# A change to a kernel

A Trainium2 kernel in raw Bass. Each change is traced through the code before it is run; then its result is given, and at the end why.

## The inputs

From the reference program:

~~~python
D_MODEL = 1024
BATCH = 1
SEQ = 256
DEPTH = 1
GRID_W = 64
CTX_LEN = 256
RMS_EPS = 1e-6
SHORT_CONV = 3
D_HYENA = 512
HYENA_ORDER = 2
HYENA_EMB_BANDS = 16
HYENA_EMB_DIM = 1 + 2 * HYENA_EMB_BANDS
HYENA_FILTER_HIDDEN = 64
HYENA_DECAY_TARGET = 1e-2
HYENA_MIN_DECAY = math.log(HYENA_DECAY_TARGET) / 1.5
HYENA_MAX_DECAY = math.log(HYENA_DECAY_TARGET) / 0.3
MLSTM_HEADS = 4
MLSTM_HEAD_DIM = 128
D_MLSTM = MLSTM_HEADS * MLSTM_HEAD_DIM
MLSTM_CHUNK = 128
N_BRANCHES = 2
HY_COLS = (HYENA_ORDER + 1) * D_HYENA
ML_COLS = 4 * D_MLSTM
GATE_COLS = 4 * MLSTM_HEADS
MERGE_COLS = N_BRANCHES * D_MODEL
ML_START = HY_COLS
GATE_START = ML_START + ML_COLS
MERGE_START = GATE_START + GATE_COLS
D_IN_PROJ = MERGE_START + MERGE_COLS
N_EXPERTS = 16
EC_CAPACITY_FACTOR = 2
D_FF_EXPERT = 2 * D_MODEL
DEPTH_2 = 2
HEAD_DIM = 64
ATTN_GROUPS = ((128, 1), (512, 4), (2048, 16))
N_GROUPS = len(ATTN_GROUPS)
HEADS_PER_GROUP = 6
N_ATTN_HEADS = N_GROUPS * HEADS_PER_GROUP
def setup_inputs(seed=0):
    out = dict(first_inputs(seed))
    for name, value in second_inputs(seed + 1).items():
        if name != "x":
            out[name + "_2"] = value
    return out
def setup_inputs(seed=0):
    import zlib
    import numpy as np
    out = dict(_drawn_inputs(seed))
    spreads = {}
    factors = {'b_ada': 3.164,
     'norm_mix_g': 8.0,
     'norm_ffn_g': 38.953,
     'hy_f_b1': 8.0,
     'hy_f_w2': 2.803,
     'hy_f_b2': 7.081,
     'hy_f_w3': 2.897,
     'ml_norm_g': 64.0,
     'rel_bias_2': 8.0,
     'b_in_2': 8.0,
     'ctx': 8.0,
     'c_ctx': 8.0,
     'b_in': 4.856,
     'ml_conv': 8.0,
     'w_branch_ml': 2.889,
     'final_norm_g': 2.704}
    for name, (base, spread) in spreads.items():
        noise = np.random.default_rng([zlib.crc32(name.encode()), seed]).standard_normal(out[name].shape)
        drawn = base * np.exp(spread * noise) if base else spread * noise
        out[name] = __import__('jax').numpy.asarray(drawn.astype(out[name].dtype))
    for name, factor in factors.items():
        out[name] = (out[name] * factor).astype(out[name].dtype)
    return out
~~~

## The kernel

This version passes the check below. Parts that the changes do not touch are left out, as marked.

~~~python
from contextlib import ExitStack
import numpy as np
import concourse.bass as bass
from concourse import mybir
F32 = mybir.dt.float32
F32R = mybir.dt.float32r
ACT = mybir.ActivationFunctionType
ALU = mybir.AluOpType
AX = mybir.AxisListType
P = 128
T = 256
D = 1024
KD = D // P
DEPTH_2 = 2
RING = 4
# ... lines 16 to 18 left out
SLOT = 4096
# ... lines 20 to 24 left out
ML0, GATE0, MERGE0 = 1536, 3584, 3600
EXPERTS, CAP, FF = 16, 32, 2048
NFFT = 511
# ... lines 28 to 30 left out
HPG = AH // NG
# ... lines 32 to 45 left out
BY_DVE = 5
# ... lines 47 to 49 left out
    def add(self, name, n, engines="V"):
        self.first[name] = len(self.engine)
        for i in range(n):
            e = engines[i % len(engines)]
            self.per[e] += 1
            self.engine.append(e)
            self.count.append(self.per[e])
# ... lines 57 to 66 left out
    def at(self, name, i=0):
        return self.first[name] + i
# ... lines 69 to 76 left out
def layer_units(units, l):
# ... lines 78 to 118 left out
    norm_units(units, f"down{l}", f"xT{l + 1}" if l < DEPTH_2 - 1 else None, 2)
def plan_units():
    u = Units()
# ... lines 122 to 154 stand in the diff
    u.add("wcol", 1)
# ... lines 156 to 201 left out
def kernel_program(nc, a, k, out):
    U = plan_units()
    with ExitStack() as ctx:
        def sb(name, cols, rows=P):
            return ctx.enter_context(nc.sbuf_tensor(name + "_sb", [rows, cols], F32))
        def sem(name):
            return ctx.enter_context(nc.semaphore(name))
        bank = [ctx.enter_context(nc.psum_tensor(f"bank{i}", [P, 512], F32)) for i in range(8)]
        arena_r = {}
        with ExitStack() as places:
            def part_tensor(name, cols):
                return places.enter_context(nc.sbuf_tensor(name + "_parts", [P, cols], F32R))
            ring_r, hT_r, hT_low, at = part_tensor("ring", RING * SLOT), part_tensor("hT", KD * T), part_tensor("hT_low", KD * T), 0
# ... lines 215 to 219 left out
        ring = sb("ring", RING * SLOT)
# ... lines 221 to 232 left out
        rel_table = nc.dram_tensor("rel_table", (AH, P, 384), F32, kind="Internal").ap()
# ... lines 234 to 246 left out
        x3 = x[:].rearrange("p (t d) -> p t d", t=2)
# ... lines 248 to 252 left out
        adarows = [region(at, 4, 512) for at in (8192, 13312, 13312)]
        zhy = region(8192, 12, T)
        win = region(10240, 2, 512)
        w3 = region(11264, 2, 512)
# ... lines 257 to 259 left out
        ctxn = region(13312, 2, D)
# ... lines 261 to 267 left out
        vx = region(19472, 2, 4, 129)
        vc = region(20504, 2, 4, 129)
# ... lines 270 to 332 left out
        hTp = tuple(v.rearrange("p k t -> p (k t)").rearrange("p (k s t) -> p k s t", k=KD // 2, s=2)
                    for v in (hT_r[:].rearrange("p (k t) -> p k t", k=KD), parts(26752, KD)))
# ... lines 335 to 339 left out
        hx_pair = (hT_r[:].rearrange("p (k t) -> p k t", k=KD), hT_low[:].rearrange("p (k t) -> p k t", k=KD))
        modulated = region(17424, KD, T)
        hc_pair = (parts(15376, KD), parts(17424, KD))
# ... lines 343 to 385 left out
        late_loads = [
# ... lines 387 to 393 left out
        names = """x_landed ctx_landed pack_b_landed pack_ac_landed tables_landed filter_landed w3_landed
# ... lines 395 to 397 left out
            y_spec z_folded half_dft_landed merged_ready bc_diag dve_step act_step var_ready sqrt_ready unit_done freed_act
            freed_dve rel_saved rel_ready moe_landed xn2_ready x1_ready aff_ready rank_ready sel_ready
# ... lines 400 to 406 stand in the diff
        half_landed = [sem(f"half{i}_landed") for i in range(RING)]
        def w_cols(w, c0, width):
            v = w.rearrange("(k p) c -> p k c", p=P)[:, :, c0:c0 + width]
            h = v.shape[1] // 2
            return [((0, h * width), v[:, 0:h]), ((h * width, (v.shape[1] - h) * width), v[:, h:])]
# ... lines 412 to 415 left out
        w_in, w_ada = a["w_in"][0], a["w_ada"][0]
        slots = []
        S_ADA = {}
        def ada_slot(batch, i):
            S_ADA[batch, i] = len(slots)
            slots.append((w_cols(w_ada, 512 * (4 * batch + i), 512), U.at(f"ada{batch}.{i}")))
        split_slots = []
        def split_slot(v, unit, i):
            h = v.shape[1] // 2
            size = h * v.shape[2]
# ... lines 426 to 429 left out
        def in_slots(c0, *last):
            first = len(slots)
            for i, (unit, j) in enumerate(last):
                split_slot(by_k(w_in)[:, :, c0 + 256 * i:c0 + 256 * i + 256], unit, j)
            return first
# ... lines 435 to 448 stand in the diff
            S_HY.append(in_slots(512 * i, (f"hy{i}", 0), (f"hy{i}", 1)))
            ada_slot(2, i)
        S_O = in_slots(ML0 + 1536, ("o", 0), ("o", 1))
# ... lines 452 to 480 left out
        def add_half(key, src, unit, part=False):
# ... lines 482 to 529 left out
        def half(n, t=ring):
            o, (kk, c) = ((N_POST + n) % RING) * SLOT, halves[n][1]
            return tuple(t[:, b:b + kk * c].rearrange("p (k c) -> p k c", k=kk) for b in (o, o + HALF))
        def slot(n, *dims):
            o = (n % RING) * SLOT
            v = ring[:, o:o + int(np.prod(dims))]
            return v.rearrange("p (k c) -> p k c", k=dims[0])
        def part(n, hi, t=ring_r):
            if n >= N_PRE:
                o = (17424, 11264)[hi] + HALF * (n - N_PRE)
                v = arena[:, o:o + HALF] if t is not ring_r else arena_r[11264][:, o - 11264:o - 11264 + HALF]
                return v.rearrange("p (k c) -> p k c", k=4)
            nk = slots[n][0][0][1].shape[1] * 2
            o = (n % RING) * SLOT + HALF * hi
            return t[:, o:o + HALF].rearrange("p (k c) -> p k c", k=nk)
        def arrived(eng, n):
            eng.wait_ge(landed[n % RING], 32 * (n // RING + 1))
        result_bank = (4, 1, 2, 3)
        freed = {"A": s["freed_act"], "V": s["freed_dve"]}
        def wait_emptied(eng, name, n=None):
            last = {}
            i0 = U.first[name]
# ... lines 552 to 561 left out
        def _(sp):
            def load(n, parts):
                for (off, size), src in parts:
                    o = (n % RING) * SLOT + off
                    dst = ring[:, o:o + size]
                    if len(src.shape) == 3:
                        dst = dst.rearrange("p (k c) -> p k c", k=src.shape[1])
                    sp.dma_start(dst, src).then_inc(landed[n % RING], 16)
            def expert_load(e, c, place=None, halved=False):
                place = c if place is None else place
                n = 2 if c < 8 else 4
                src = E2[e, c - 8] if c >= 8 else (E1, E3)[c // 4][e, :, 2 * (c % 4):2 * (c % 4) + 2]
                if halved:
                    dst = expert_slot(place, n)
                    sp.dma_start(dst[:, 0:n // 2], src[:, 0:n // 2]).then_inc(expert_landed[place % XRING], 16)
                    sp.dma_start(dst[:, n // 2:n], src[:, n // 2:n]).then_inc(s["last_half_landed"], 16)
                    return
# ... lines 579 to 584 stand in the diff
                        sp.wait_ge(s["unit_done"], U.at("bc5", 1) + 1)
                        for h in range(2):
                            sp.dma_start(part(N_PRE + h, 0, arena),
                                         by_k(a["w_out"][0])[:, 4 * h:4 * h + 4, 512:D]).then_inc(s["out_landed"], 16)
                    if n in (RING + 1, RING + 2):
# ... lines 590 to 608 stand in the diff
            def first_load(j, landed, parts=(0, 1)):
                for q in parts:
                    sp.dma_start(first_place[j][q], E1[0, :, 2 * j + q]).then_inc(landed, 16)
            first_load(2, s["extra2_landed"])
            sp.wait_ge(s["unit_done"], U.at("brh1") + 1)
            expert_load(0, 0, place_of(0))
            sp.wait_ge(s["unit_done"], U.at("brh3") + 1)
# ... lines 616 to 619 left out
            sp.wait_ge(s["unit_done"], U.at("out1", 1) + 1)
            for j in (5, 6):
                expert_load(0, j, place_of(j))
            sp.wait_ge(s["unit_done"], U.at("out1.last") + 1)
            for j in (7, 8, 9):
                expert_load(0, j, place_of(j))
            sp.wait_ge(s["unit_done"], U.at("route") + 1)
# ... lines 627 to 637 left out
            for n, (src, _, _, _) in enumerate(halves):
# ... lines 639 to 645 left out
                for l in range(DEPTH_2):
# ... lines 647 to 653 left out
                    if 1 <= i <= 3:
                        h = HPG * (i - 1)
                        src = bass.AP(rel_table.tensor, 127 + h * P * 384, [[383, P], [P * 384, HPG], [1, T]])
                        sp.dma_start(relB[:, h:h + HPG], src).then_inc(s["lay_landed"], 16)
                    if i == 4:
                        src = bass.AP(a["b_in_2"].tensor, l * IN2 + V_R, [[0, P], [0, 2], [1, 2048]])
# ... lines 660 to 666 left out
                    if n == half_at["ff", l] + RING:
                        for dst, w in ((ln2[:, 0], "ln2_g_2"), (ln2[:, 1], "ln2_b_2")):
                            sp.dma_start(dst, spread_row(a[w], l * D, D)).then_inc(s["ln2_landed"], 16)
            for i in range(4):
                t, h = divmod(i, 2)
                sp.wait_ge(s["y_ready"], i + 1)
                sp.dma_start(out[0, t * P:(t + 1) * P, 512 * h:512 * h + 512],
                             x3[:, t, 512 * h:512 * h + 512]).then_inc(s["out_saved"], 16)
# ... lines 675 to 677 left out
        def _(pool):
# ... lines 679 to 685 left out
            for dst, src in pack_ac_loads:
# ... lines 687 to 697 stand in the diff
                    pool.wait_ge(s["pre_hi"], m + 1)
                    low, high, raw = (v.rearrange("p k c -> p (k c)") for v in (part(n, 0), part(n, 1), part(n, 0, ring)))
                    for q in range(4):
                        c = slice(512 * q, 512 * q + 512)
# ... lines 702 to 708 stand in the diff
                             (fnorm, spread_row(a["final_norm_g"], 0, D))):
                g.dma_start(dst, src).then_inc(s["moe_landed"], 16)
            low_parts(in_mixer, len(split_slots))
            for n in range(len(halves)):
                pool.wait_ge(s["hi_ready"], n + 1)
                low, high = half(n, ring_r)
                if n == 1:
                    for q in range(4):
                        g.tensor_tensor(low[:, q], half(n)[0][:, q], high[:, q].bitcast(F32), ALU.subtract).then_inc(s["first_lo"], 1)
# ... lines 718 to 720 left out
                g.tensor_tensor(low, half(n)[0], high.bitcast(F32), ALU.subtract).then_inc(s["lo_ready"], 1)
        @block.scalar
        def _(act):
# ... lines 724 to 729 left out
            def take(name, i=0):
                u = U.at(name, i)
                assert U.engine[u] == "A", name
                act.wait_ge(s["unit_done"], u + 1)
                return bank[u % 8]
            def give(ins):
                ins.then_inc(s["freed_act"], 1)
            def root(k, dst, src):
                act.wait_ge(s["var_ready"], k)
                A.activation(dst, src, ACT.Sqrt).then_inc(s["sqrt_ready"], 1)
# ... lines 740 to 751 left out
            def ada_row(batch, i):
                b = take(f"ada{batch}.{i}")
# ... lines 754 to 772 stand in the diff
                assert split_slots[m] == n
                cast[0] += 1
                if n < N_PRE:
                    arrived(act, n)
# ... lines 777 to 782 stand in the diff
                    if U.engine[U.at(name, i)] == "A":
# ... lines 784 to 790 left out
            act.wait_ge(s["m_ready"], 1)
# ... lines 792 to 807 stand in the diff
                        high_part(second)
# ... lines 809 to 816 left out
            def silu_conv(k, dst):
                act.wait_ge(s["conv_done"], k + 1)
                A.activation(dst, dst, ACT.Silu).then_inc(s["qk_ready"], 1)
            raw("kx", 2, 16, 0)
            act.wait_ge(s["x_split"], 1)
# ... lines 822 to 831 stand in the diff
            silu_conv(0, kT[:, 0:2])
# ... lines 833 to 837 left out
            raw("q0", 1, 12, 4)
            act.wait_ge(s["softplus_arg"], 1)
# ... lines 840 to 845 stand in the diff
# ... lines 846 to 1075 left out
        def _(dve):
# ... lines 1077 to 1082 left out
            def take(name, i=0):
                u = U.at(name, i)
                assert U.engine[u] == "V", name
                dve.wait_ge(s["unit_done"], u + 1)
                return bank[u % 8]
            def give(ins):
                ins.then_inc(s["freed_dve"], 1)
            def tt(o, i0, i1, op=ALU.mult):
                return V.tensor_tensor(o, i0, i1, op)
# ... lines 1092 to 1122 left out
            def mean_square(src3, t0, n):
                for t in range(n):
                    for h in range(2):
                        ins = V.bn_stats(bn[:, t0 + t, h], src3[:, t, h * 512:(h + 1) * 512])
                    link(ins)
                    link(V.bn_aggr(sm[:, 16 + 2 * (t0 + t):18 + 2 * (t0 + t)], bn[:, t0 + t].rearrange("p h c -> p (h c)")))
# ... lines 1129 to 1131 left out
            def spectrum(name, j, i):
                o, f, q = i // 4, (i // 2) % 2, i % 2
                give(V.tensor_scalar(filtK[:, o, q, f], take(name, j)[:], dftw[:, f:f + 1], None, ALU.mult))
            def ada_row(batch, i):
                b = take(f"ada{batch}.{i}")
                if batch:
                    dve.wait_ge(s["unit_done"], U.at(f"adacol{batch - 1}", 3 if batch > 1 else 0) + 1)
                give(V.tensor_copy(adarows[batch][:, i], b[:]))
# ... lines 1140 to 1166 left out
            dve.sem_inc(s["rel_ready"], 1)
# ... lines 1168 to 1174 stand in the diff
                    b = take(f"adacol{batch}", i)[:].rearrange("p (c g s) -> p c s g", c=4, g=4)[:, :, 0:2]
# ... lines 1176 to 1192 left out
            for d in range(BY_DVE):
                V.tensor_scalar(modulated[:, d], modulated[:, d], gcol[:, d:d + 1], adaT[:, d, 0:1],
# ... lines 1195 to 1201 stand in the diff
                        b = take(name, i)
                        for j in range(2):
                            d = 2 * i + j
# ... lines 1205 to 1210 stand in the diff
            dve.sem_inc(s["ctx_var"], 1)
            dve.wait_ge(s["ctx_sqrt"], 1)
            link(V.reciprocal(sm[:, 14:16], sm[:, 10:12]))
# ... lines 1214 to 1221 stand in the diff
                dve.wait_ge(s["freed_act"], U.count[last_unit])
                src = praw[:, k % 4]
# ... lines 1224 to 1230 left out
                for j in range(2):
# ... lines 1232 to 1235 left out
                    if j == 0:
# ... lines 1237 to 1250 stand in the diff
            for name, dst in (("vx", vx), ("vc", vc)):
# ... lines 1252 to 1267 left out
            link(tt(gl_pair[1], gl[:, 0:96], gl_pair[0].bitcast(F32), ALU.subtract))
            dve.sem_inc(s["lf_ready"], 1)
# ... lines 1270 to 1276 stand in the diff
            link(V.tensor_reduce(rsm[:, 0:2], rw(1).rearrange("p (d t) -> p d t", d=2), AX.X, ALU.max))
            link(V.tensor_scalar(rsm[:, 0:2], rsm[:, 0:2], 0.0, None, ALU.max))
            link(V.tensor_scalar(rsm[:, 2:4], rsm[:, 0:2], -1.0, None, ALU.mult))
            link(tt(rsm[:, 4:5], rsm[:, 0:1], rw(0)[:, T - 1:T], ALU.subtract))
            link(tt(rsm[:, 5:6], rsm[:, 1:2], rw(0)[:, T:T + 1], ALU.subtract))
# ... lines 1282 to 1287 stand in the diff
                                      rw(3)[:, 2 * T - 1:T - 1:-1], rsm[:, 5:6], ALU.max, ALU.max))
            link(tt(rw(2), rw(2), rw(4), ALU.subtract))
# ... lines 1290 to 1449 left out
            dve.sem_inc(s["router_scaled"], 1)
# ... lines 1451 to 1480 left out
            dve.sem_inc(s["soft_arg"], 1)
# ... lines 1482 to 1639 left out
            def split(pair, i, b):
                link(V.tensor_copy(flat(pair[0], i), b[:]))
                give(tt(flat(pair[1], i), b[:], flat(pair[0], i).bitcast(F32), ALU.subtract))
# ... lines 1643 to 1808 left out
        def _(pe):
            M = nc.tensor
            def open_unit(name, i=0):
                u = U.at(name, i)
                if u >= 8:
                    v = u - 8
                    pe.wait_ge(freed[U.engine[v]], U.count[v])
                return bank[u % 8]
            def close(ins):
                ins.then_inc(s["unit_done"], 1)
            def mm(o, l, r, first=True, last=True):
# ... lines 1820 to 1833 stand in the diff
                high, low = part(n, 1), part(n, 0)
                for j in range(2):
# ... lines 1836 to 1840 left out
                    if j == 0:
                        pe.wait_ge(s["pre_lo"], split_slots.index(n) + 1)
# ... lines 1843 to 1845 left out
            def split_N(name, i, n0, pair, t, made=None, between=None):
# ... lines 1847 to 1872 left out
            def ada_product(batch, i):
                arrived(pe, S_ADA[batch, i])
                w = slot(S_ADA[batch, i], 8, 512)
                b = open_unit(f"ada{batch}.{i}")
                for q in range(2):
                    for g in range(4):
                        ins = mm(b[32 * g:32 * g + 32, :], sTad[:, 2 * g + q], w[:, 2 * g + q], q == 0, q == 1)
                close(ins)
# ... lines 1881 to 1898 left out
            def spectrum(name, j, i):
                o, f, q = i // 4, (i // 2) % 2, i % 2
                b = open_unit(name, j)
                for t in range(2):
                    ins = mm(b[:], dft[:, q, t, f * P:(f + 1) * P], filt[:, t, o, q], t == 0, t == 1)
                close(ins)
            def keep_clock(b, n):
                for i in range(n):
                    mm(b[:, 0:P], ident[:], ident[:])
# ... lines 1908 to 1919 left out
            def ada_slab(b, i):
                arrived(pe, i)
                w = slot(i, 2, 2048)
                for q in range(2):
                    for g in range(4):
                        ins = mm(b[32 * g:32 * g + 32, :], sTad[:, 2 * i + q], w[:, q, 512 * g:512 * g + 512],
                                 i < 2 and q == 0, i in (0, 3) and q == 1)
# ... lines 1927 to 1937 stand in the diff
# ... lines 1938 to 1941 left out
# ... lines 1942 to 1959 stand in the diff
                ins = tr(b[:, c * P:(c + 1) * P], adarows[0][:, 0, c * P:(c + 1) * P])
# ... lines 1961 to 2008 stand in the diff
# ... lines 2009 to 2016 left out
            pe.wait_ge(s["late_landed"], 16 * len(late_loads))
            b = open_unit("mgate")
            for i in range(4):
# ... lines 2020 to 2026 stand in the diff
            for name, i in (("crow", 1), ("xrow", 0)):
# ... lines 2028 to 2035 left out
                for d in range(2):
# ... lines 2037 to 2039 left out
                    for t in range(2):
                        for z in range(2):
# ... lines 2042 to 2047 stand in the diff
# ... lines 2048 to 2222 left out
            def expert(e, pair, second, last=False):
# ... lines 2224 to 2286 left out
                if last:
# ... lines 2288 to 2290 left out
                    for q in range(2):
                        for h in range(2):
                            ins = scatter(1, 2 * h + q, bank[6 + h][:, q * T:(q + 1) * T], q == 1)
                        if q == 0:
                            ins.then_inc(s["unit_done"], 1)
                            pe.wait_ge(s["unit_done"], U.at("result", 1) + 1)
# ... lines 2297 to 2305 left out
            with pe.Fori(2, EXPERTS - 2, 2) as e:
                expert(e, e, 0)
# ... lines 2308 to 2313 stand in the diff
                return high, low
            def mm3(o, lhs, rhs, first, last):
                mm(o, lhs[0], rhs[0], first, False)
                mm(o, lhs[0], rhs[1], False, False)
                return mm(o, lhs[1], rhs[0], False, last)
            def both(pair, *at):
                return tuple(v[at] for v in pair)
            def tokens(q, t):
# ... lines 2322 to 2336 stand in the diff
            def cols_T(o, n, c, xT, nk):
                w = weights(n)
# ... lines 2339 to 2354 left out
            def first_chunk_N(name, n, turned, count):
                for t in range(2):
                    b = open_unit(name, t)
                    for q in range(KD):
                        if t == 0 and q == 6:
                            turn_x(turned, 1, count)
                        if q % 4 == 0:
                            wait_emptied(pe, f"{turned}.{t}", q // 4 + 1)
# ... lines 2363 to 2369 left out
            def chunk_N(name, i0, n, width, xT, made=None):
                banks = [open_unit(name, i0 + t) for t in range(2)]
# ... lines 2372 to 2386 stand in the diff
                        ins.then_inc(s["slots_used"], 1)
            for l in range(DEPTH_2):
# ... lines 2389 to 2414 left out
                for j in range(HPG):
# ... lines 2416 to 2418 left out
                    def pair_scores():
                        pair = (j, j + 1)
# ... lines 2421 to 2560 left out
    half = np.outer(np.arange(P) + 0.5, n) * (2 * np.pi / NFFT)
    half = np.stack([np.cos(half), np.sin(half)])
# ... lines 2563 to 2567 left out
    tt = np.linspace(0.0, 1.0, T, dtype=f)[:, None]
# ... lines 2569 to 2573 left out
    win = np.exp(-tt * deltas).astype(f)
# ... lines 2575 to 2657 left out
~~~

## The check

Each version is built for the chip and then run in the instruction-level simulator with its race detector on. The run must end, and the outputs must be finite and agree with the reference within bounds. A version can fail by a data race, a semaphore race, a deadlock, NaN or inf, wrong values, a read of memory that it has not written, or a refusal by the build. The simulator fills memory that was never written with NaN and refuses most reads of bytes that still belong to an earlier tile.

## Change 1, to the kernel above

~~~diff
--- before.py
+++ after.py
@@ -122,33 +122,33 @@
     u.add("pack_b", 1)
     u.add("sin1", 1)
     u.add("sin2", 1)
-    u.add("ada0.0", 1, "A")
     u.add("filt0", 4)
     u.add("filt1", 4)
+    u.add("ada0.0", 1, "A")
     u.add("hx", 4, "A")
     u.add("pack_ac", 1)
     u.add("reltab", 1)
-    u.add("spec0", 5, "AV")
+    u.add("spec0", 4, "AV")
     u.add("ada0.1", 1)
-    u.add("spec5", 1)
+    u.add("spec4", 1)
     u.add("adacol0", 1)
     u.add("unused", 5)
-    u.add("spec6", 2, "AV")
+    u.add("spec5", 3, "AV")
     u.add("kx", 2, "A")
     u.add("hc", 4, "AV")
+    u.add("vx", 2)
     u.add("kc", 2, "A")
-    u.add("ada1.0", 1, "A")
-    u.add("vx", 2)
     u.add("vc", 2)
     u.add("mgT", 1)
     u.add("q0", 1, "A")
     u.add("mgate", 1)
     u.add("q1", 1, "A")
+    u.add("ada1.0", 1, "A")
     u.add("ada1.1", 1)
     u.add("ada1.2", 1, "A")
-    u.add("ada1.3", 1)
     u.add("crow", 2)
     u.add("xrow", 2)
+    u.add("ada1.3", 1)
     u.add("hy0", 2, "A")
     u.add("adacol1", 4)
     u.add("ada2.0", 1, "A")
@@ -400,7 +400,7 @@
             row_masked row_spread rows_gathered rows_copied gathered slots_used xg_copied xg_scaled sg_copied hact a_read hT_evac
             sgT_evac y_evac x_summed scat_done acc_done lay_landed vr_landed ln1_landed ln2_landed extra2_landed extra3_landed hi_ready
             lo_ready first_lo x_hi out_saved y_ready exp_done x_done yr_ready sc_ready
-            soft_arg sg_turned hT_turned aff_exp router_scaled x_mod_act x_mod_dve slab_used key_landed sums_inverted vb_landed last_half_landed spared folded diag_ready tri_rounded""".split()
+            soft_arg sg_turned hT_turned aff_exp router_scaled x_mod_act x_mod_dve slab_used sums_inverted vb_landed last_half_landed spared folded diag_ready tri_rounded""".split()
         s = {n: sem(n) for n in names}
         landed = [sem(f"slot{i}_landed") for i in range(RING)]
         expert_landed = [sem(f"expert{i}_landed") for i in range(XRING)]
@@ -435,14 +435,12 @@
         for i in range(4):
             slots.append(([((2048 * q, 2048), w_ada.rearrange("(k p) c -> p k c", p=P)[:, 2 * i + q, 0:2048]) for q in range(2)],
                           U.at(f"ada0.{min(i, 1)}")))
-        S_KC = len(slots)
-        slots.append((w_cols(w_in, ML0 + 512, 512), U.at("kc", 1)))
-        ada_slot(1, 0)
+        S_K = in_slots(ML0 + 512, ("kc", 0), ("kc", 1))
         S_V = len(slots)
         for h in range(2):
             split_slot(by_k(w_in)[:, 4 * h:4 * h + 4, ML0 + 1024:ML0 + 1536], "vc", 1)
         S_Q = in_slots(ML0, ("q0", 0), ("q1", 0))
-        for i in range(1, 4):
+        for i in range(4):
             ada_slot(1, i)
         S_HY = []
         for i in range(3):
@@ -579,6 +577,9 @@
                 sp.dma_start(expert_slot(place, n), src).then_inc(expert_landed[place % XRING], 16)
             sp.dma_start(ident[:], k["ident"]).then_inc(s["pack_b_landed"], 16)
             sp.dma_start(colB[0:80], a["pack_b"]).then_inc(s["pack_b_landed"], 16)
+            sp.dma_start(w3.rearrange("p o c -> p (o c)"), a["pack_w3"]).then_inc(s["w3_landed"], 16)
+            sp.dma_start(x3, a["x"][0].rearrange("(t p) d -> p t d", p=P)).then_inc(s["x_landed"], 16)
+            sp.dma_start(win.rearrange("p t c -> p (t c)"), k["win"]).then_inc(s["win_landed"], 16)
             for n, (parts, last) in enumerate(slots):
                 if n >= RING:
                     if n == S_OUT:
@@ -590,19 +591,10 @@
                         sp.wait_ge(s["slab_used"], n - RING)
                     else:
                         sp.wait_ge(s["unit_done"], slots[n - RING][1] + 1)
-                if n == S_KC:
-                    (off, size), src = parts[0]
-                    dst = ring[:, (n % RING) * SLOT + off:(n % RING) * SLOT + off + size]
-                    sp.dma_start(dst.rearrange("p (k c) -> p k c", k=src.shape[1]), src).then_inc(s["key_landed"], 16)
-                    sp.sem_inc(landed[n % RING], 16)
-                load(n, parts[1:] if n == S_KC else parts)
-                if n == 0:
-                    sp.dma_start(w3.rearrange("p o c -> p (o c)"), a["pack_w3"]).then_inc(s["w3_landed"], 16)
-                    sp.dma_start(x3, a["x"][0].rearrange("(t p) d -> p t d", p=P)).then_inc(s["x_landed"], 16)
-                    sp.dma_start(win.rearrange("p t c -> p (t c)"), k["win"]).then_inc(s["win_landed"], 16)
+                load(n, parts)
                 if n == 1:
                     sp.dma_start(dft.rearrange("p a b c -> p (a b c)"), k["dft"]).then_inc(s["tables_landed"], 16)
-                if n == S_KC:
+                if n == S_K + 1:
                     sp.dma_start(ctxn, a["ctx"][0].rearrange("(t p) d -> p t d", p=P)).then_inc(s["ctx_landed"], 16)
             wait_emptied(sp, "hT")
             sp.wait_ge(s["unit_done"], U.at("uf1", 3) + 1)
@@ -687,11 +679,6 @@
                 g.dma_start(dst, src).then_inc(s["pack_ac_landed"], 16)
             for dst, src in small_loads:
                 g.dma_start(dst, src).then_inc(s["small_landed"], 16)
-            pool.wait_ge(s["unit_done"], U.at("spec5") + 1)
-            for dst, src in late_loads:
-                g.dma_start(dst, src).then_inc(s["late_landed"], 16)
-            g.memset(vx[:, :, :, 128:129], 1.0)
-            g.memset(vc[:, :, :, 128:129], 1.0).then_inc(s["vaug_ones"], 1)
             def low_parts(m0, m1):
                 for m in range(m0, m1):
                     n = split_slots[m]
@@ -702,7 +689,13 @@
                         ins = g.tensor_tensor(low[:, c], raw[:, c], high[:, c].bitcast(F32), ALU.subtract)
                     ins.then_inc(s["pre_lo"], 1)
             in_mixer = split_slots.index(S_BR)
-            low_parts(0, in_mixer)
+            low_parts(0, 1)
+            pool.wait_ge(s["unit_done"], U.at("spec4") + 1)
+            for dst, src in late_loads:
+                g.dma_start(dst, src).then_inc(s["late_landed"], 16)
+            g.memset(vx[:, :, :, 128:129], 1.0)
+            g.memset(vc[:, :, :, 128:129], 1.0).then_inc(s["vaug_ones"], 1)
+            low_parts(1, in_mixer)
             pool.wait_ge(s["unit_done"], U.at("num3.1") + 1)
             for dst, src in ((ltmask.rearrange("p t s -> p (t s)"), k["ltmask"]), (iota, k["iota"]),
                              (w_router, a["w_router"][0].rearrange("(p k) c -> p k c", p=P)),
@@ -754,19 +747,17 @@
                 if batch:
                     act.wait_ge(s["unit_done"], U.at(f"adacol{batch - 1}", 3 if batch > 1 else 0) + 1)
                 give(A.copy(adarows[batch][:, i], b[:]))
-            give(A.copy(adarows[0][:, 1], take("ada0.0")[:]))
             root(1, sm[:, 8:10], sm[:, 4:6])
             act.wait_ge(s["x_inverse"], 1)
             for t in range(2):
                 ins = A.activation(xn[:, t], x3[:, t], ACT.Identity, scale=sm[:, 12 + t:13 + t])
             ins.then_inc(s["x_norm"], 1)
+            give(A.copy(adarows[0][:, 1], take("ada0.0")[:]))
             for i in range(4):
                 give(A.copy(modulated[:, 2 * i:2 * i + 2].rearrange("p k t -> p (k t)"), take("hx", i)[:]))
             def spectrum(name, j, i):
                 o, f, q = i // 4, (i // 2) % 2, i % 2
                 give(A.activation(filtK[:, o, q, f], take(name, j)[:], ACT.Identity, scale=dftw[:, f:f + 1]))
-            for i in (0, 2, 4):
-                spectrum("spec0", i, i)
             cast = [0]
             def high_part(n):
                 m = cast[0]
@@ -777,6 +768,10 @@
                 else:
                     act.wait_ge(s["out_landed"], 32)
                 A.copy(part(n, 1), part(n, 0, ring if n < N_PRE else arena)).then_inc(s["pre_hi"], 1)
+            spectrum("spec0", 0, 0)
+            spectrum("spec0", 2, 2)
+            high_part(S_K)
+            high_part(S_K + 1)
             def modulate(name, dst3, g0, src, sh0=0):
                 act.wait_ge(s["m_ready"], 2)
                 for i in range(4):
@@ -792,16 +787,18 @@
             for d in range(BY_DVE, KD):
                 A.activation(modulated[:, d], modulated[:, d], ACT.Identity, scale=gcol[:, d:d + 1],
                              bias=adaT[:, d, 0:1]).then_inc(s["x_mod_act"], 1)
-            spectrum("spec6", 0, 6)
             act.wait_ge(s["x_mod_act"], KD - BY_DVE)
             act.wait_ge(s["x_mod_dve"], BY_DVE)
             A.copy(hx_pair[0], modulated).then_inc(s["x_high"], 1)
-            act.wait_ge(s["unit_done"], U.at("spec6", 1) + 1)
+            spectrum("spec5", 0, 5)
+            spectrum("spec5", 2, 7)
             act.dma_start(arena[:, 24616:25640], k["half_dft"]).then_inc(s["half_dft_landed"], 16)
             act.wait_ge(s["rel_ready"], 1)
             act.dma_start(rel_table, relbuf.unsqueeze(1).broadcast_to([AH, P, 384])).then_inc(s["rel_saved"], 16)
+            high_part(S_V)
             act.wait_ge(s["ctx_var"], 1)
             A.activation(sm[:, 10:12], sm[:, 6:8], ACT.Sqrt).then_inc(s["ctx_sqrt"], 1)
+            high_part(S_V + 1)
             def raw(name, n, tile0, k, second=None):
                 for i in range(n):
                     if i and second is not None:
@@ -822,10 +819,7 @@
             modulate("hc", modulated, 8, 1)
             wait_emptied(act, "hc")
             A.copy(hc_pair[0], modulated).then_inc(s["c_high"], 1)
-            high_part(S_V)
-            high_part(S_V + 1)
             raw("kc", 2, 16, 2)
-            ada_row(1, 0)
             act.wait_ge(s["late_landed"], 16 * len(late_loads))
             A.copy(ident_r[:], ident[:])
             A.copy(tri_r.rearrange("p d s t -> p (d s t)"), tri.rearrange("p d s t -> p (d s t)")).then_inc(s["tri_rounded"], 1)
@@ -840,6 +834,7 @@
             link(A.activation(gl[:, 96:128], gl[:, 96:128], ACT.Exp, scale=-1.0))
             A.activation(gl[:, 96:128], gl[:, 96:128], ACT.Ln, bias=cst[:, 1:2]).then_inc(s["softplus_l"], 1)
             raw("q1", 1, 14, 5)
+            ada_row(1, 0)
             ada_row(1, 2)
             high_part(S_HY[0])
             high_part(S_HY[0] + 1)
@@ -1168,7 +1163,7 @@
             for i in (1, 3):
                 spectrum("spec0", i, i)
             give(tt(adarows[0][:, 0], take("ada0.1")[:], adarows[0][:, 1], ALU.add))
-            spectrum("spec5", 0, 5)
+            spectrum("spec4", 0, 4)
             def ada_columns(batch):
                 c0 = 16 * batch
                 for i in range(4):
@@ -1195,7 +1190,6 @@
                                 ALU.mult, ALU.add).then_inc(s["x_mod_dve"], 1)
             gains(8, 1, 8, C_NMIX)
             dve.sem_inc(s["m_ready"], 1)
-            spectrum("spec6", 1, 7)
             def modulate(name, dst3, g0, src, sh0=0):
                 for i in range(4):
                     if U.engine[U.at(name, i)] == "V":
@@ -1205,6 +1199,8 @@
                             ins = V.tensor_scalar(dst3[:, d], b[:, j * T:(j + 1) * T], gcol[:, g0 + d:g0 + d + 1],
                                                   adaT[:, sh0 + d, src:src + 1], ALU.mult, ALU.add)
                         give(ins)
+            dve.wait_ge(s["x_high"], 1)
+            tt(hx_pair[1], modulated, hx_pair[0].bitcast(F32), ALU.subtract).then_inc(s["x_split"], 1)
             dve.wait_ge(s["ctx_landed"], 16)
             mean_square(ctxn, 2, 2)
             variance(2)
@@ -1214,8 +1210,7 @@
             for t in range(2):
                 ins = V.tensor_scalar(ctxn[:, t], ctxn[:, t], sm[:, 14 + t:15 + t], None, ALU.mult)
             ins.then_inc(s["ctx_norm"], 1)
-            dve.wait_ge(s["x_high"], 1)
-            tt(hx_pair[1], modulated, hx_pair[0].bitcast(F32), ALU.subtract).then_inc(s["x_split"], 1)
+            spectrum("spec5", 1, 6)
             dve.wait_ge(s["x_split"], 1)
             modulate("hc", modulated, 8, 1)
             def conv(k, dst, wc, stride, rows, last_unit):
@@ -1237,14 +1232,13 @@
                         link(ins)
                 ins.then_inc(s["conv_done"], 1)
             conv(0, kT[:, 0:2], D_MLC + 4, 8, 4, U.at("kx", 0))
+            dve.wait_ge(s["c_high"], 1)
+            tt(hc_pair[1], modulated, hc_pair[0].bitcast(F32), ALU.subtract).then_inc(s["c_split"], 1)
             conv(1, kT[:, 2:4], D_MLC + 6, 8, 4, U.at("kx", 1))
             conv(2, kcT[:, 0:2], D_MLC + 4, 8, 1, U.at("kc", 0))
             conv(3, kcT[:, 2:4], D_MLC + 6, 8, 1, U.at("kc", 1))
             dve.wait_ge(s["vaug_ones"], 1)
             dve.wait_ge(s["late_landed"], 16 * len(late_loads))
-            dve.wait_ge(s["c_high"], 1)
-            dve.wait_ge(s["unit_done"], U.at("kc", 1) + 1)
-            tt(hc_pair[1], modulated, hc_pair[0].bitcast(F32), ALU.subtract).then_inc(s["c_split"], 1)
             gate_weights = w_gate[:].rearrange("p (k c) -> p k c", k=KD)
             link(V.tensor_copy(wg_pair[0], gate_weights))
             tt(wg_pair[1], gate_weights, wg_pair[0].bitcast(F32), ALU.subtract).then_inc(s["wg_split"], 1)
@@ -1270,7 +1264,6 @@
             conv(4, qT[:, 0:2], D_MLC + 0, 8, 4, U.at("q0"))
             conv(5, qT[:, 2:4], D_MLC + 2, 8, 4, U.at("q1"))
             ada_row(1, 1)
-            ada_row(1, 3)
             give(V.tensor_copy(rw(0), take("crow", 0)[0:4, :]))
             give(V.tensor_copy(rw(1), take("crow", 1)[0:4, :]))
             dve.wait_ge(s["freed_dve"], U.count[U.at("crow", 1)])
@@ -1282,6 +1275,7 @@
             dve.sem_inc(s["w_row_arg"], 1)
             give(V.tensor_copy(rw(2), take("xrow", 0)[0:4, :]))
             give(V.tensor_copy(rw(3), take("xrow", 1)[0:4, :]))
+            ada_row(1, 3)
             dve.wait_ge(s["freed_dve"], U.count[U.at("xrow", 1)])
             link(V.tensor_tensor_scan(rw(4)[:, 0:T], rw(3)[:, 0:T], rw(3)[:, 0:T], rsm[:, 4:5], ALU.max, ALU.max))
             link(V.tensor_tensor_scan(rw(4)[:, 2 * T - 1:T - 1:-1], rw(3)[:, 2 * T - 1:T - 1:-1],
@@ -1820,14 +1814,6 @@
                 return M.matmul(o, l, r, start=first, stop=last)
             def tr(o, i):
                 return M.transpose(o, i, ident[:])
-            def gemm_T(name, i, w, cols, xT, nk=KD, turned=None):
-                b = open_unit(name, i)
-                for j, c in enumerate(cols):
-                    for q in range(nk):
-                        if turned and i + j == 0 and q % 2 == 0:
-                            wait_emptied(pe, turned, q // 2 + 1)
-                        ins = mm(b[:, j * T:(j + 1) * T], w[:, q, c:c + P], xT[:, q], q == 0, q == nk - 1)
-                close(ins)
             def split_T(name, i, n, pair, nk=KD, c0=0):
                 b = open_unit(name, i)
                 pe.wait_ge(s["pre_hi"], split_slots.index(n) + 1)
@@ -1927,11 +1913,11 @@
                         if i in (1, 2) and (q, g) == (1, 3):
                             ins.then_inc(s["slab_used"], 1)
                 return ins
-            close(ada_slab(open_unit("ada0.0"), 0))
-            keep_clock(bank[U.at("sin1") % 8], 2)
+            keep_clock(bank[U.at("sin1") % 8], 9)
             pe.wait_ge(s["w3_landed"], 16)
             filter_rows(0)
             filter_rows(1)
+            close(ada_slab(open_unit("ada0.0"), 0))
             pe.wait_ge(s["x_norm"], 1)
             turn("hx", xn)
             pe.wait_ge(s["pack_ac_landed"], 16 * len(pack_ac_loads))
@@ -1942,18 +1928,18 @@
             pe.wait_ge(s["small_landed"], 16 * len(small_loads))
             b = open_unit("reltab")
             close(mm(b[0:AH, 0:384], rel_bias, onehot))
+            b = open_unit("ada0.1")
+            ada_slab(b, 1)
             pe.wait_ge(s["tables_landed"], 16)
             pe.wait_ge(s["skip_added"], 1)
             wait_emptied(pe, "filt1")
-            b = open_unit("ada0.1")
-            ada_slab(b, 1)
             for i in range(2):
                 spectrum("spec0", i, i)
             ada_slab(b, 2)
-            for i in range(2, 5):
+            for i in range(2, 4):
                 spectrum("spec0", i, i)
             close(ada_slab(b, 3))
-            spectrum("spec5", 0, 5)
+            spectrum("spec4", 0, 4)
             wait_emptied(pe, "ada0.1")
             b = open_unit("adacol0")
             for c in range(4):
@@ -1961,48 +1947,48 @@
             ins.then_inc(s["unit_done"], 6)
             for i in range(5):
                 open_unit("unused", i)
-            for i in range(2):
-                spectrum("spec6", i, 6 + i)
+            for i in range(3):
+                spectrum("spec5", i, 5 + i)
             def spread(name, dg):
                 for n in range(2):
                     b = open_unit(name, n)
                     for d in range(4):
                         ins = mm(b[:, d * P:(d + 1) * P], ones[:], dg[:, 4 * n + d])
                     close(ins)
-            def gemm_slot_T(n, name, i0, xT, turned, nk=KD, width=512):
-                arrived(pe, n)
-                w = slot(n, nk, width)
-                for i in range(width // 256):
-                    gemm_T(name, i0 + i, w, (256 * i, 256 * i + P), xT, nk, turned)
             def slots_T(n, name, pair):
                 for i in range(2):
                     split_T(name, i, n + i, pair)
-            pe.wait_ge(s["key_landed"], 16)
-            w = slot(S_KC, KD, 512)
+            def key_products(j, kx):
+                c = slice(j * P, (j + 1) * P)
+                o = [b[:, j * T:(j + 1) * T] for b in kx]
+                for i in range(2):
+                    if j == 0:
+                        pe.wait_ge(s["pre_hi"], split_slots.index(S_K + i) + 1)
+                    for q in range(KD):
+                        mm(o[i], part(S_K + i, 1)[:, q, c], hx_pair[0][:, q], q == 0, False)
+                pe.wait_ge(s["x_split"], 1)
+                for i in range(2):
+                    for q in range(KD):
+                        mm(o[i], part(S_K + i, 1)[:, q, c], hx_pair[1][:, q], False, False)
+                for i in range(2):
+                    if j == 0:
+                        pe.wait_ge(s["pre_lo"], split_slots.index(S_K + i) + 1)
+                    for q in range(KD):
+                        ins = mm(o[i], part(S_K + i, 0)[:, q, c], hx_pair[0][:, q], False, q == KD - 1)
+                    if j == 1:
+                        close(ins)
+            pe.wait_ge(s["x_high"], 1)
             kx = [open_unit("kx", i) for i in range(2)]
-            def key_product(i, j, q):
-                return mm(kx[i][:, j * T:(j + 1) * T], w[:, q, 256 * i + j * P:256 * i + (j + 1) * P], modulated[:, q],
-                          q == 0, q == KD - 1)
-            for q0 in (0, 4):
-                if q0:
-                    arrived(pe, S_KC)
-                for i in range(2):
-                    for q in range(q0, q0 + 4):
-                        if i == 0:
-                            pe.wait_ge(s["x_mod_dve"], q + 1) if q < BY_DVE else pe.wait_ge(s["x_mod_act"], q - BY_DVE + 1)
-                        key_product(i, 0, q)
-            for i in range(2):
-                for q in range(KD):
-                    ins = key_product(i, 1, q)
-                close(ins)
+            for j in range(2):
+                key_products(j, kx)
             pe.wait_ge(s["ctx_norm"], 1)
             turn("hc", ctxn)
-            gemm_slot_T(S_KC, "kc", 0, modulated, "hc")
-            ada_product(1, 0)
-            for name, pair, made in (("vx", hx_pair, "x_split"), ("vc", hc_pair, "c_split")):
-                pe.wait_ge(s[made], 1)
-                for t in range(2):
-                    split_N(name, t, S_V, pair, t)
+            for t in range(2):
+                split_N("vx", t, S_V, hx_pair, t)
+            pe.wait_ge(s["c_split"], 1)
+            slots_T(S_K, "kc", hc_pair)
+            for t in range(2):
+                split_N("vc", t, S_V, hc_pair, t)
             pe.wait_ge(s["wg_split"], 1)
             b = open_unit("mgT")
             for i, pair in enumerate((hx_pair, hc_pair)):
@@ -2020,7 +2006,7 @@
                 ins = M.transpose(b[:, 16 * i:16 * i + 16], gT[:, i * P:(i + 1) * P], ident[0:16, 0:16])
             close(ins)
             split_T("q1", 0, S_Q + 1, hx_pair)
-            for i in range(1, 4):
+            for i in range(3):
                 ada_product(1, i)
             pe.wait_ge(s["tri_rounded"], 1)
             pe.wait_ge(s["lf_ready"], 1)
@@ -2042,6 +2028,7 @@
                             ins = mm(b[0:4, d * T + t * P:d * T + (t + 1) * P], G4_pair[z][:, 2 * i + t, 2 * d], ident_r[:],
                                      False, z + t == 2)
                 close(ins)
+            ada_product(1, 3)
             slots_T(S_HY[0], "hy0", hx_pair)
             ada_turn(1)
             ada_product(2, 0)
@@ -2308,6 +2295,9 @@
                 expert(e + 1, e, 1)
             expert(EXPERTS - 2, EXPERTS - 2, 0)
             expert(EXPERTS - 1, EXPERTS - 2, 1, True)
+            def high_weights(n):
+                pe.wait_ge(s["hi_ready"], n + 1)
+                return half(n, ring_r)[1]
             def weights(n):
                 pe.wait_ge(s["lo_ready"], n + 1)
                 low, high = half(n, ring_r)
@@ -2322,15 +2312,16 @@
                 v = hTp[q // 4][:, q % 4, :, t * P:(t + 1) * P]
                 return v[:, 0], v[:, 1]
             def wide_T(units, n, c, pair, nk):
-                w = weights(n)
+                w = high_weights(n)
                 banks = [open_unit(*u) for u in units]
                 x_ = [pair[2 * q // nk][:, q % (nk // 2)] for q in range(nk)]
                 for i, b in enumerate(banks):
                     for q in range(nk):
-                        mm(b[:], w[0][:, q, c + i * P:c + (i + 1) * P], x_[q].rearrange("p s t -> p (s t)"), q == 0, False)
+                        mm(b[:], w[:, q, c + i * P:c + (i + 1) * P], x_[q].rearrange("p s t -> p (s t)"), q == 0, False)
+                w = weights(n)[1]
                 for i, b in enumerate(banks):
                     for q in range(nk):
-                        ins = mm(b[:, 0:T], w[1][:, q, c + i * P:c + (i + 1) * P], x_[q][:, 0], False, q == nk - 1)
+                        ins = mm(b[:, 0:T], w[:, q, c + i * P:c + (i + 1) * P], x_[q][:, 0], False, q == nk - 1)
                     close(ins)
             def unit_wide(name, i, n):
                 wide_T([(name, 2 * i), (name, 2 * i + 1)], n, 0, hTp, KD)
@@ -2372,15 +2363,19 @@
                 steps = 2 if width == 512 else 1
                 nk = KD // steps
                 for h in range(steps):
-                    w = weights(n + h)
+                    w = high_weights(n + h)
                     if made:
                         wait_emptied(pe, made, 4 * h + 4)
                     for t in range(2):
+                        x_ = [tokens(k, t) if xT is hTp else both(xT, slice(None), k, slice(t * P, (t + 1) * P))
+                              for k in range(h * nk, (h + 1) * nk)]
+                        o = banks[t][:, 0:width]
                         for q in range(nk):
-                            kt_ = h * nk + q
-                            x_ = tokens(kt_, t) if xT is hTp else both(xT, slice(None), kt_, slice(t * P, (t + 1) * P))
-                            ins = mm3(banks[t][:, 0:width], x_,
-                                      both(w, slice(None), q, slice(0, width)), kt_ == 0, kt_ == KD - 1)
+                            for z in range(2):
+                                mm(o, x_[q][z], w[:, q, 0:width], h + q + z == 0, False)
+                        low = weights(n + h)[1]
+                        for q in range(nk):
+                            ins = mm(o, x_[q][0], low[:, q, 0:width], False, (h, q) == (steps - 1, nk - 1))
                         if h == steps - 1:
                             close(ins)
                     if h < steps - 1:
~~~

### Trace

1. The hunks, in order.
 - Unit plan: `ada0.0` goes behind `filt1`; `spec0/5/6` become `spec0` (4), `spec4`, `spec5` (3); `vx` goes before `kc`; `ada1.0` and `ada1.3` move later. Banks are `u % 8`.
 - Semaphores: `key_landed` goes.
 - Slots: `S_KC` (one slot) becomes split slots `S_K`, `S_K+1`; `ada1.0` moves behind `S_Q`.
 - SP: w3, x, win load before slot 0; ctx loads at slot `S_K + 1`.
 - Pool: `low_parts(0, 1)`, then the late loads behind `spec4`, then the rest.
 - ACT: new places for the `ada0.0` copy, spectra, `high_part`, `ada_row(1, 0)`.
 - DVE: `x_split`, `c_split`, spectra and `ada_row(1, 3)` move.
 - PE: `gemm_T` goes; `key_products` comes; `keep_clock` 9; `ada0.0` later.
 - Post stage: `wide_T` and `chunk_N` use high weights before waiting for low.

2. Unit numbers after: pack_b 0, sin 1-2, filt0 3-6, filt1 7-10, ada0.0 11, hx 12-15, pack_ac 16, reltab 17, spec0 18-21, ada0.1 22, spec4 23, adacol0 24, unused 25-29, spec5 30-32, kx 33-34, hc 35-38, vx 39-40, kc 41-42, vc 43-44, mgT 45, q0 46, mgate 47, q1 48, ada1.0-1.2 49-51, crow 52-53, xrow 54-55, ada1.3 56, hy0 57-58. The increment of 6 on `adacol0` takes `unit_done` from 24 to 30, which matches units 24-29.

3. Do closes on PE follow that order? filter rows, `close(ada_slab(open_unit("ada0.0"), 0))`, hx, pack_ac, reltab; ada0.1 is opened early but closed after spectra 0-3, then spec4, spec5, kx, hc, vx, kc, vc, mgT. Later q1, ada1.0-1.2, crow, xrow, ada1.3, hy0. All match.

4. Do the `give` calls match the per-engine counts? ACT: ada0.0, hx, spec0.0, spec0.2, spec5.0, spec5.2, kx, hc.0, hc.2, kc, q0, q1, ada1.0, ada1.2. These are the A units in plan order ("AV" gives A, V, A for `spec5`). DVE: spec0.1, spec0.3, ada0.1, spec4, adacol0, spec5.1, hc.1, hc.3, vx, vc, then ada1.1, crow, xrow, ada1.3. In order as well, so the counted waits in `open_unit` keep their meaning.

5. Does DVE read `adarows[0][:, 1]` before ACT writes it, now that ACT copies it later? ada0.1 is unit 22, so PE waits for unit 14 (hx.2, A). ACT gives ada0.0 before hx.2 in its FIFO. DVE waits on ada0.1's close. Ordered.

6. Bank reuse. ada0.1 opens bank 6 (last unit 14); spectra 18-21 use banks 2-5, so the open group is not disturbed. spec5 (30, 31, 32) waits for 22, 23, 24. kx waits for unused 25, 26, vx for 31 and 32, kc for 33 and 34, mgate for vx.0. Is there a cycle at vx? DVE evacuates vx after `conv(3)`, which needs kc. PE computes kc and vc without waiting for vx to be freed: vc waits for 35, 36, mgT for 37, q0 for 38. mgate (47) first needs vx.0, and DVE reaches it once kc and `wg_split` are done. No cycle.
 `keep_clock` writes bank 1 (sin1). It stood after the sin2 product before too; the new count adds only writes. The waits preceding it are left out.

7. Slots: 0-3 slabs, S_K 4-5, S_V 6-7, S_Q 8-9, ada1.0-1.3 10-13, S_HY[0] 14-15, ada2.0 16. Slot 4 waits for ada0.0, slots 5 and 6 for `slab_used` 1 and 2, slot 7 for ada0.1. Slot 4 lands by `landed[0]` = 32 + 32 = 64, which is what `arrived` asks. Slots 8 and 9 wait for kc.0 and kc.1, the last readers of slots 4 and 5. Slots 10 and 11 wait for vc.1, 12 for q0, 13 for q1, 14 for ada1.0, 15 for ada1.1. Each unit is closed earlier on PE than the user of the new slot.

8. Does ACT's high half (offset 2048 of a slot) hit slab data that PE still reads? The new DMA fills only the lower 2048, but ACT waits for its landing, which SP issues only after the slab is used. Ordered. `split_slots` is now K, K+1, V, V+1, Q, ...; ACT calls `high_part` K, K+1, V, V+1. The S_Q calls are in left-out lines, then S_HY[0]. The assertion holds on the printed part.

9. `key_products`: for j = 0, `pre_hi` 1 and 2, then `x_split`, then `pre_lo` 1 and 2. Pool's m = 0 waits only for `pre_hi`; m = 1 follows spec4, which PE closes without waiting for `pre_lo`. Columns: slot i holds 256 columns from ML0+512+256i, the same as `256 * i + j * P` earlier. Start flags: j = 1's `first_mm` clears the bank's bits only after j = 0's group ended, so the left half's data stays, as the Trainium skill's PSUM page has it (bits, not data). The three products per unit are complete: high-high, high-low, low-high.

10. `modulated` and `hc_pair[1]` are both at 17424. Before, DVE waited for kc because PE read `modulated`. Now kc reads `hc_pair`, so the removed wait guards nothing. `tt(hc_pair[1], modulated, ...)` waits for `c_high`, ACT's last read, and overwrites in place. PE waits for `c_split` before kc. For x, ACT waits for `x_split` ahead of `modulate("hc")`, and so does DVE.

11. `x_split` is now earlier, possibly while spectra 5-7 run, and writes `hT_low`. Does that alias `filt` or `dft`? The half DFT goes to arena 24616-25640 only after `spectrum("spec5", 2, 7)`, unit 32, which replaces the removed wait. The definition of `filt` is left out; nothing printed places it on `hT_low`.

12. Late loads and the memsets wait for spec4 rather than index 5. Earlier, indices 6 and 7 could still be reading; now 5, 6, 7 can. Index 5 is o = 1, q = 1: its `filt` block is read by 7 as well, so no `filt` block is newly exposed. Its `dft` block (q = 1, f = 0) is, but that lies at 24616 if it shares the half-DFT place. The destinations of the late loads are left out.

13. ctx at 13312-15360 now loads after `slab_used` 1, later than before. adarows[1] shares it, and ada1.0 follows q1, well after `turn("hc", ctxn)`. DVE's `ada_row(1, 3)` precedes the xrow wait: PE's ada1.3 needs q1 freed and slot 13 only, so no cycle, and the `>=` wait stays true.

14. `wide_T`: `hi_ready` n+1 covers the high half; `weights(n)[1]` is the low half. `chunk_N`: the start is `h + q + z == 0` per bank, the stop at the last low product. Both token banks carry all three products and `ins` is a low product before `slots_used`. No term is lost.

15. The slot total before S_O goes from 22 to 23, so later ring places shift by one. Printed uses take `n % RING`, `N_PRE`, `N_POST` and `place_of`; their definitions are left out.

16. Nothing printed fails. The riskiest new access is PE's read of `part(S_K + i, ·)` from a ring slot that slabs used; it closes with `arrived(act, n)` followed by the `pre_hi` and `pre_lo` waits. What remains is the ring shift and the hidden region places. The forecast is a pass.

Verdict before the run: it passes the check (chance of passing: 77 in 100).

### Result

The version passed the check.

## Why change 1 passed

A near version deadlocked:

~~~text
DeadlockException: Deadlock detected!
simulate(): machine quiescent with 29 timeline(s) still parked — deadlock:
  core 0 I-1424: parked on SemWait { wait: SyncWait { sync_type: semaphore, id: 158, ant_name: Some("freed_act"), wait_mode: sem_ge_imm, wait_value: Some(14), wait_reg: None }, receive_overhead_ns: 4 }
  core 0 I-3246: parked on SemWait { wait: SyncWait { sync_type: semaphore, id: 113, ant_name: Some("c_high"), wait_mode: sem_ge_imm, wait_value: Some(1), wait_reg: None }, receive_overhead_ns: 7 }
[cut]
~~~

From that version to this one (the hunks that bear on the fault; 16 others are left out):

~~~diff
--- before.py
+++ after.py
@@ -129,11 +129,10 @@
     u.add("pack_ac", 1)
     u.add("reltab", 1)
-    u.add("spec0", 5, "AV")
+    u.add("spec0", 4, "AV")
     u.add("ada0.1", 1)
-    u.add("spec5", 1)
+    u.add("spec4", 1)
     u.add("adacol0", 1)
     u.add("unused", 5)
-    u.add("spec6", 2, "AV")
-    u.add("ada1.0", 1, "A")
+    u.add("spec5", 3, "AV")
     u.add("kx", 2, "A")
     u.add("hc", 4, "AV")
@@ -145,9 +144,10 @@
     u.add("mgate", 1)
     u.add("q1", 1, "A")
+    u.add("ada1.0", 1, "A")
     u.add("ada1.1", 1)
     u.add("ada1.2", 1, "A")
-    u.add("ada1.3", 1)
     u.add("crow", 2)
     u.add("xrow", 2)
+    u.add("ada1.3", 1)
     u.add("hy0", 2, "A")
     u.add("adacol1", 4)
@@ -822,5 +820,4 @@
             wait_emptied(act, "hc")
             A.copy(hc_pair[0], modulated).then_inc(s["c_high"], 1)
-            ada_row(1, 0)
             raw("kc", 2, 16, 2)
             act.wait_ge(s["late_landed"], 16 * len(late_loads))
@@ -838,4 +835,5 @@
             A.activation(gl[:, 96:128], gl[:, 96:128], ACT.Ln, bias=cst[:, 1:2]).then_inc(s["softplus_l"], 1)
             raw("q1", 1, 14, 5)
+            ada_row(1, 0)
             ada_row(1, 2)
             high_part(S_HY[0])
~~~

The easiest break is order. `freed_act` is one counter: `U.count` numbers ACT's units in plan order, so ACT must `give` in that order.

Near version, ACT counts: `ada0.0` 1, `hx` 2-5, `spec0` 6-8, `spec6` 9, `ada1.0` 10, `kx` 11-12, `hc` 13-14. But ACT ran `ada_row(1, 0)` only after `modulate("hc", ...)`, `wait_emptied(act, "hc")` and the `c_high` copy. By that wait it had given 5 + 3 + 1 + 2 + 2 = 13. By its name and arguments (the body is left out) the wait asks for `hc`'s last count, 14. The fourteenth give stood behind it in ACT's own stream. The message shows `freed_act` at 14 and another instruction parked on `c_high`, likely DVE before `c_split`. The message names no engine.

Now the plan puts `ada1.0` behind `q1`, and `ada_row(1, 0)` follows `raw("q1", 1, 14, 5)`. `hc` ends at count 5 + 2 + 2 + 2 + 2 = 13, and exactly 13 gives precede the wait. The kernel before the change held too: `ada1.0` followed `kc` in both plan and ACT code. The deciding rule comes from the code. Elsewhere `x_split` and `c_split` keep their `x_high` and `c_high` waits.

The trace in hindsight. The forecast was right. Step 4 decided it: ACT and DVE gives follow plan order, the property that the near version lacked. It tied this to `open_unit` only and never tested `wait_emptied(act, "hc")`, where the near version most likely stuck. Recounted: `unit_done` 24 to 30, slots 4 to 16, `landed[0]` 64, slot total 22 to 23. Steps 8, 11, 12 and 15 leaned on left-out lines (`S_Q` casts, the places of `filt` and the late loads, the later ring). For the simulator the pass settles these doubts; on the chip they are not run.

To carry over. When units are moved in a plan whose per-engine counts serve as semaphore targets, list each engine's `give` calls in code order beside the plan and check every counted wait, including an engine's wait on its own counter.
